# A change to a kernel

A Trainium2 kernel in Tile. Each change is traced through the code before it is run; then its result is given, and at the end why.

## The inputs

From the reference program:

~~~python
D_MODEL = 1024
BATCH = 1
SEQ = 512
DEPTH = 2
N_A_LAYERS = (DEPTH + 1) // 2
N_B_LAYERS = DEPTH - N_A_LAYERS
GDN_HEADS = 8
GDN_HEAD_DIM = 128
GDN_WIDTH = GDN_HEADS * GDN_HEAD_DIM
GDN_CONV = 4
GDN_CHUNK = 64
NSA_HEADS = 16
NSA_GROUPS = 4
NSA_HPG = NSA_HEADS // NSA_GROUPS
NSA_HEAD_DIM = 64
NSA_WIDTH = NSA_HEADS * NSA_HEAD_DIM
CMP_BLOCK = 32
CMP_STRIDE = 16
CMP_HIDDEN = 2 * NSA_HEAD_DIM
SEL_BLOCK = 64
TOP_N = 16
WINDOW = 512
Q_BLOCK = 128
N_BRANCHES = 3
N_KV_PARTS = 2 * N_BRANCHES
REL_BUCKETS = 32
REL_MAX_DIST = 128
MOE_GROUPS = 4
MOE_EXPERTS_PER_GROUP = 4
MOE_EXPERTS = MOE_GROUPS * MOE_EXPERTS_PER_GROUP
MOE_TOP_K = 2
MOE_HIDDEN = 256
DEEPNORM_ALPHA = (2 * DEPTH) ** 0.25
DEEPNORM_BETA = (8 * DEPTH) ** -0.25
LN_EPS = 1e-5
NORM_EPS = 1e-6
NEG_INF = -1e30
CHUNK = 64
EPS = 1e-6
NEG_INF_2 = -1e30
N_BRANCH = 3
BR_WIDTH = 512
SGU_BLOCK = 128
SGU_GROUPS = 8
SGU_GROUP_DIM = BR_WIDTH // SGU_GROUPS
MLA_HEADS = 8
MLA_NOPE = 64
MLA_ROPE = 32
MLA_V = 64
def setup_inputs(seed=0):
    out = dict(first_inputs(seed))
    for name, value in second_inputs(seed + 1).items():
        if name != "x":
            out[name + "_2"] = value
    return out
def setup_inputs(seed=0):
    import zlib
    import numpy as np
    out = dict(_drawn_inputs(seed))
    spreads = {}
    factors = {'gdn_norm_w': 6.586,
     'cmp_k_pos': 8.0,
     'cmp_v_pos': 2.831,
     'moe_b_grp': 3.454,
     'moe_b_rt': 6.01,
     'sgu_ln_b_2': 4.929,
     'mla_q_norm_g_2': 4.828,
     'mla_kv_norm_g_2': 3.101}
    for name, (base, spread) in spreads.items():
        noise = np.random.default_rng([zlib.crc32(name.encode()), seed]).standard_normal(out[name].shape)
        drawn = base * np.exp(spread * noise) if base else spread * noise
        out[name] = jnp.asarray(drawn.astype(out[name].dtype))
    for name, factor in factors.items():
        out[name] = (out[name] * factor).astype(out[name].dtype)
    return out
~~~

## The kernel

This version passes the check below. Parts that the changes do not touch are left out, as marked.

~~~python
import math
from contextlib import ExitStack, contextmanager
import ml_dtypes
import numpy as np
import concourse.bass as bass
import concourse.tile as tile
from concourse import mybir
from concourse._compat import with_exitstack
F32 = mybir.dt.float32
F32R = mybir.dt.float32r
BF = mybir.dt.bfloat16
I32 = mybir.dt.int32
# ... lines 13 to 17 left out
D = 1024
# ... lines 19 to 52 left out
class Net:
    def __init__(self, ctx, tc, I, out, dbg):
# ... lines 55 to 58 left out
        self.lnp = ctx.enter_context(tc.tile_pool(name="lnp", bufs=1))
# ... lines 60 to 186 left out
def gdn(net, xt, aside):
# ... lines 188 to 191 left out
    with ExitStack() as cx:
# ... lines 193 to 217 left out
        with ExitStack() as c1:
# ... lines 219 to 226 left out
            net.split(wabh, wabl, wab)
            XN = p1.tile([128, 32, 64], F32, name="XN")
            A67 = p1.tile([128, 32, 96], F32, name="A67")
            G.memset(XT, 0.0)
            G.memset(XN, 0.0)
            ab = net.psum("br")
            for k in range(8):
                net.mm3(ab[:16], wabh[:, k * 16:k * 16 + 16], wabl[:, k * 16:k * 16 + 16], xh[:, k], xl[:, k],
                        k == 0, k == 7)
            abs_ = p1.tile([16, T], F32, name="abs_")
            V.tensor_copy(abs_, ab[:16])
            tp = net.psum("tp", (128, 4, 128))
            for t in range(NT):
                PE.transpose(tp[:, t, :16], abs_[:, t * 128:t * 128 + 128], net.ident[:16, :16])
            v3 = lambda n: st[n].rearrange("p (t h) -> p t h", h=8)
            bc = lambda a: a.unsqueeze(1).to_broadcast([128, 4, 8])
            V.tensor_tensor(v3("g"), tp[:, :, 0:8], bc(row[:, 128:136]), op=OP.add)
            V.scalar_tensor_tensor(st["t0"], st["g"], -1.0, st["g"], op0=OP.mult, op1=OP.max)
            S.activation(v3("beta"), tp[:, :, 8:16], AF.Tanh, scale=0.5)
            S.activation(st["t0"], st["t0"], AF.Exp, scale=-1.0)
            ea = gp.tile([128, 8], F32, name="ea")
            S.activation(ea, row[:, 136:144], AF.Exp)
            S.activation(st["t0"], st["t0"], AF.Ln, bias=1.0)
            V.tensor_scalar(st["beta"], st["beta"], 0.5, 0.5, op0=OP.mult, op1=OP.add)
            V.scalar_tensor_tensor(st["g"], st["g"], 0.0, st["t0"], op0=OP.max, op1=OP.add)
            V.scalar_tensor_tensor(v3("g"), v3("g"), -1.0, bc(ea), op0=OP.mult, op1=OP.mult)
            gps = net.psum("br")
            PE.matmul(gps[:, :32], lhsT=net.c["triu"], rhs=st["g"], start=True, stop=True)
            V.tensor_copy(st["gc"], gps[:, :32])
            tg = net.psum("tp", (128, 4, 128))
            PE.transpose(tg[:32, 0], st["gc"], net.ident)
            gct = gp.tile([32, 128], F32, name="gct")
            V.tensor_copy(gct, tg[:32, 0])
            nc.scalar.dma_start(gcd.rearrange("t h s -> (t h) s"), gct)
            S.activation(st["eg"], st["gc"], AF.Exp)
            def conv_silu(c, ps, dst, eng):
                acc = pz.tile([128, T], F32, name="acc", tag="acc", bufs=2)
                th = pz.tile([128, T], F32, name="th", tag="th", bufs=2)
                S.activation(acc, ps, AF.Copy, scale=cw[:, c * 4 + 3:c * 4 + 4])
                for j in range(1, 4):
                    V.scalar_tensor_tensor(acc[:, j:], ps[:, :T - j], cw[:, c * 4 + 3 - j:c * 4 + 4 - j],
                                           acc[:, j:], op0=OP.mult, op1=OP.add)
                S.activation(th, acc, AF.Tanh, scale=0.5)
                if eng is V:
                    V.scalar_tensor_tensor(dst, th, 1.0, acc, op0=OP.add, op1=OP.mult)
                else:
                    S.activation(th, th, AF.Copy, bias=1.0)
                    G.tensor_tensor(dst, th, acc, op=OP.mult)
            sq = p1.tile([128, 128], F32, name="sq")
            def inv_norm(i, h, key, out):
                def evac(b, m, tp):
                    for t in range(NT):
                        S.activation(sq, tp[:, t], AF.Square, accum_out=st[key][:, t * 8 + h:t * 8 + h + 1])
                net.transpose_tile(lambda t: kq[:, h, i, t * 128:t * 128 + 128], NT, evac)
                V.tensor_scalar(st["t1"][:, h::8], st[key][:, h::8], 4e-6, None, op0=OP.add)
                net.rpow(out[:, h::8], st["t1"][:, h::8])
            def k_head(h):
                inv_norm(0, h, "ssk", st["abk"])
                c = lambda n: st[n][:, h::8]
                V.scalar_tensor_tensor(c("vb"), c("beta"), 0.5, c("abk"), op0=OP.mult, op1=OP.mult)
                V.tensor_tensor(c("abk"), c("abk"), c("abk"), op=OP.mult)
                V.tensor_tensor(c("abk"), c("abk"), c("beta"), op=OP.mult)
                V.scalar_tensor_tensor(c("nb"), c("abk"), -1.0, c("eg"), op0=OP.mult, op1=OP.mult)
                R = p1.tile([128, NT, 128], F32, name="R", tag="R", bufs=2)
                nc.scalar.dma_start(R, gcd[:, h].partition_broadcast(128))
                d1 = p1.tile([128, NT, 128], F32, name="d1", tag="d1", bufs=2)
                V.tensor_tensor(d1, c("gc").unsqueeze(2).to_broadcast([128, NT, 128]), R, op=OP.subtract)
                G.tensor_tensor(d1, d1, net.c["m_a"].unsqueeze(1).to_broadcast([128, NT, 128]), op=OP.add)
                S.activation(d1, d1, AF.Exp)
                A = p1.tile([128, NT, 128], F32, name="A", tag="A", bufs=2)
                kk = net.psum("br", (128, NT, 128))
                for t in range(NT):
                    ts = slice(t * 128, t * 128 + 128)
                    PE.matmul(kk[:, t], lhsT=kq[:, h, 0, ts], rhs=kq[:, h, 0, ts], start=True, stop=True)
                for t in range(NT):
                    V.scalar_tensor_tensor(A[:, t], kk[:, t], st["abk"][:, t * 8 + h:t * 8 + h + 1], d1[:, t],
                                           op0=OP.mult, op1=OP.mult)
                for b in range(4):
                    s = slice(b * 32, b * 32 + 32)
                    nc.scalar.dma_start(AD[b, :, h].rearrange("t r j -> r t j"), A[s, :, s])
# ... lines 307 to 318 stand in the diff
                V.tensor_scalar(c("rqs"), c("rqs"), 128.0 ** -0.5, None, op0=OP.mult)
                V.scalar_tensor_tensor(c("rq2"), c("rqs"), 1.0 / 128.0, c("rqs"), op0=OP.mult, op1=OP.mult)
# ... lines 321 to 330 stand in the diff
            nc.scalar.dma_start(AS, AD.rearrange("b t h r j -> (b t h) r j"))
            X = p1.tile([128, 32, 32], F32, name="X")
            G.memset(X, 0.0)
            G.memset(X.rearrange("p r c -> p (r c)")[:, ::33], 1.0)
            tmp = p1.tile([128, 256], F32, name="tmp")
            for j in range(31):
                n, m = 31 - j, j + 1
                tv = tmp[:, :n * m].rearrange("p (n m) -> p n m", m=m)
                V.tensor_tensor(tv, AS[:, j + 1:, j:j + 1].to_broadcast([128, n, m]),
                                X[:, j:j + 1, :m].to_broadcast([128, n, m]), op=OP.mult)
                V.tensor_tensor(X[:, j + 1:, :m], X[:, j + 1:, :m], tv, op=OP.subtract)
            Xt = AS
            V.tensor_copy(Xt, X.rearrange("p r c -> p c r"))
            nc.scalar.dma_start(XD.rearrange("b h r c -> (b h) r c"), X)
            nc.scalar.dma_start(XTD.rearrange("b h r c -> (b h) r c"), Xt)
            for b in range(4):
                s = slice(b * 32, b * 32 + 32)
                nc.scalar.dma_start(XT[s, :, s], XTD[b].rearrange("h r c -> r h c"))
# ... lines 349 to 355 stand in the diff
                p = net.psum("br", (128, 8, 32))
                for h in range(8):
                    th = t * 8 + h
                    for i in range(2):
                        a, b = slice(64 * i, 64 * i + 32), slice(64 * i + 32, 64 * i + 64)
                        PE.matmul(p[a, h], lhsT=A67[b, th, 64:96], rhs=XT[b, th, b], start=True, stop=True)
                for i in range(2):
                    a = slice(64 * i, 64 * i + 32)
                    net.copy(W6[a], p[a])
                p = net.psum("br", (128, 8, 32))
                for h in range(8):
                    th = t * 8 + h
                    for i in range(2):
                        a = slice(64 * i, 64 * i + 32)
                        PE.matmul(p[a, h], lhsT=XN[a, th, 0:32], rhs=W6[a, h], start=True, stop=True)
                    PE.matmul(p[32:64, h], lhsT=W6[0:32, h], rhs=XN[0:32, th, 0:32], start=True, stop=True)
                for i in range(2):
                    a, b = slice(64 * i, 64 * i + 32), slice(64 * i + 32, 64 * i + 64)
                    S.activation(XT[a, hs, b], p[a], AF.Copy, scale=-1.0)
                V.tensor_scalar(XN[32:64, hs, 0:32], p[32:64], -1.0, None, op0=OP.mult)
                W7 = p1.tile([64, 8, 64], F32, name="W7", tag="W7")
                p = net.psum("br", (128, 8, 64))
                for h in range(8):
                    th = t * 8 + h
                    PE.matmul(p[:64, h], lhsT=A67[64:128, th, 0:64], rhs=XT[64:128, th, 64:128], start=True, stop=True)
                net.copy(W7, p[:64])
                p = net.psum("br", (128, 8, 64))
                for h in range(8):
                    th = t * 8 + h
                    PE.matmul(p[:64, h], lhsT=XN[:64, th, 0:64], rhs=W7[:, h], start=True, stop=True)
                S.activation(XT[:64, hs, 64:128], p[:64], AF.Copy, scale=-1.0)
# ... lines 387 to 392 stand in the diff
                        c = st["vb"][:, t * 8 + m:t * 8 + m + 1]
                        if t % 2:
                            S.activation(vs[:, t], tp[:, t], AF.Copy, scale=c)
# ... lines 396 to 406 stand in the diff
            p3 = c2.enter_context(tc.tile_pool(name="gdn3", bufs=1))
            def prep(t):
                ts = slice(t * 128, t * 128 + 128)
                hs = slice(t * 8, t * 8 + 8)
                t2 = lambda n: p3.tile([128, 8, 128], F32, name=n, tag=n, bufs=2)
                R = t2("R")
                nc.sync.dma_start(R, gcd[t].rearrange("h s -> (h s)").partition_broadcast(128))
                d2 = t2("d2")
                for h in range(8):
                    V.scalar_tensor_tensor(d2[:, h], R[:, h], st["gc"][:, t * 8 + h:t * 8 + h + 1], net.c["m_b"],
                                           op0=OP.subtract, op1=OP.min)
                S.activation(d2, d2, AF.Exp)
                ek = p3.tile([128, 8], F32, name="ek", tag="ek", bufs=2)
                ed = p3.tile([128, 8], F32, name="ed", tag="ed", bufs=2)
                V.tensor_tensor(ek, R[:, :, 127], st["gc"][:, hs], op=OP.subtract)
                S.activation(ek, ek, AF.Exp)
                S.activation(ed, R[:, :, 127], AF.Exp)
                if t:
                    S.activation(R, R, AF.Exp)
                    V.tensor_tensor(R, kq[:, :, 1, ts], R, op=OP.mult)
                for b in range(2):
                    qk = net.psum("br")
                    for j in range(4):
                        h = b * 4 + j
                        PE.matmul(qk[:, j * 128:j * 128 + 128], lhsT=kq[:, h, 0, ts], rhs=kq[:, h, 1, ts], start=True, stop=True)
                    dv = d2[:, b * 4:b * 4 + 4].rearrange("p h c -> p (h c)")
                    V.tensor_tensor(dv, qk, dv, op=OP.mult)
                kd = None
                if t < NT - 1:
                    kd = t2("kd")
                    def k_evac(b, m, tp):
                        for j in range(m):
                            c = ek[:, b + j:b + j + 1]
                            if j % 2:
                                S.activation(kd[:, b + j], tp[:, j], AF.Copy, scale=c)
                            else:
                                V.tensor_scalar(kd[:, b + j], tp[:, j], c, None, op0=OP.mult)
                    net.transpose_tile(lambda h: kq[:, h, 0, ts], 8, k_evac)
                vp = t2("vp")
                nc.sync.dma_start(vp.rearrange("p h e -> p (h e)"), vd[ts])
                return R, d2, ed, kd, vp
            def state(t, R, d2, ed, kd, vp):
                so = p3.tile([128, 8], F32, name="so", tag="so", bufs=2)
                ops = []
                for b in range(2):
                    hb = slice(b * 4, b * 4 + 4)
                    ts = slice(t * 128, t * 128 + 128)
                    if t:
                        ks = net.psum()
                        for j in range(4):
                            PE.matmul(ks[:, j * 128:j * 128 + 128], lhsT=kq[:, b * 4 + j, 0, ts], rhs=St[:, b * 4 + j], start=True, stop=True)
                        for j in range(4):
                            h = b * 4 + j
                            V.scalar_tensor_tensor(vp[:, h], ks[:, j * 128:j * 128 + 128], st["nb"][:, t * 8 + h:t * 8 + h + 1],
                                                   vp[:, h], op0=OP.mult, op1=OP.add)
                    wp = net.psum()
                    for j in range(4):
                        h = b * 4 + j
                        PE.matmul(wp[:, j * 128:j * 128 + 128], lhsT=XT[:, t * 8 + h], rhs=vp[:, h], start=True, stop=True)
                    ws = p3.tile([128, 4, 128], F32, name="ws", tag="ws", bufs=2)
                    net.copy(ws.rearrange("p h e -> p (h e)"), wp)
                    op_ = net.psum("o", (128, 4, 128))
                    ops.append(op_)
                    for j in range(4):
                        h = b * 4 + j
                        if t:
                            PE.matmul(op_[:, j], lhsT=R[:, h], rhs=St[:, h], start=True, stop=False)
                        PE.matmul(op_[:, j], lhsT=d2[:, h], rhs=ws[:, j], start=not t, stop=True)
                    if t < NT - 1:
                        sp = net.psum("br")
                        for j in range(4):
                            PE.matmul(sp[:, j * 128:j * 128 + 128], lhsT=kd[:, b * 4 + j], rhs=ws[:, j], start=True, stop=True)
                        if t:
                            for j in range(4):
                                h = b * 4 + j
                                V.scalar_tensor_tensor(St[:, h], St[:, h], ed[:, h:h + 1], sp[:, j * 128:j * 128 + 128],
                                                       op0=OP.mult, op1=OP.add)
                        else:
                            net.copy(St[:, hb].rearrange("p h e -> p (h e)"), sp)
                    sq = p3.tile([128, 128], F32, name="sq", tag="sq")
# ... lines 487 to 515 left out
            for t in range(NT):
                ys.append(scaled(t, *state(t, *a)))
# ... lines 518 to 562 left out
def mix_out(net, l, chunks, yh, yl, resid, rp, done):
# ... lines 564 to 566 left out
    for t in range(NT):
        r = rp.tile([128, D], F32, name="r", tag="r", bufs=NT)
        nc.gpsimd.dma_start(r, resid(t))
        rt.append(r)
        stt.append(net.lnp.tile([128, 2, 6], F32, name="bst", tag="bst", bufs=4))
# ... lines 572 to 581 left out
class Moe:
    def __init__(self, net, cx, l):
        self.net, self.l, self.Y = net, l, net.Y
        nc, tc = net.nc, net.tc
        self.mp = mp = cx.enter_context(tc.tile_pool(name="moe", bufs=1))
# ... lines 587 to 603 left out
    def route(self, t, h):
# ... lines 605 to 616 left out
        self.h.append(h)
        if t == NT - 1:
            self.dispatch()
    def dispatch(self):
# ... lines 621 to 624 left out
        def s(*n, d=F32):
            name = f"q{len(self.small)}"
            self.small.append(name)
# ... lines 628 to 774 left out
    def experts(self):
# ... lines 776 to 789 left out
        def up(e, xh, xl, steps):
            pg = net.psum()
            for c in range(4):
# ... lines 793 to 795 left out
                if steps:
                    steps.pop(0)()
# ... lines 798 to 801 left out
        def down(e, hh, hl):
# ... lines 803 to 813 left out
            scat.append(sc)
        n = self.net.I[f"m_w{self.l}"].shape[0]
        with net.longer(*self.places()):
# ... lines 817 to 822 left out
            for e in range(n):
                steps = list(hs[e - 1][2]) if e else []
                if e < n - 1:
                    x.append(operand(e + 1, 8, "xe", self.xr[(e + 1) % XR]))
                    steps += x[e + 1][2]
                rows(e + XR)
                hs.append(up(e, *x[e][:2], steps))
# ... lines 830 to 833 left out
    def combine(self, done):
# ... lines 835 to 839 left out
        for t, r in enumerate(self.h):
            y = []
            for k in range(2):
                y.append(mp.tile([128, D], F32, name="yk", tag=("yo", "hT")[k], bufs=2))
# ... lines 844 to 874 left out
def _prep_nsa(i, a):
# ... lines 876 to 883 left out
    for n in "kv":
        w1.append(i[f"cmp_{n}_w1"].reshape(2, 8, 128, 128).transpose(0, 2, 1, 3).reshape(2, 128, RING))
        w2.append(i[f"cmp_{n}_w2"])
        p = i[f"cmp_{n}_pos"].T
        ps.append(np.concatenate([p, np.concatenate([p[:, 1:], np.zeros((64, 1), p.dtype)], 1)], 0))
# ... lines 889 to 947 left out
def nsa(net, xt):
# ... lines 949 to 952 left out
    with ExitStack() as cx:
# ... lines 954 to 964 left out
        with ExitStack() as c1:
# ... lines 966 to 975 left out
            for i in range(2):
# ... lines 977 to 980 left out
                Xs.append(X)
# ... lines 982 to 1020 left out
            def k_evac(m, ps):
                net.copy(kT[:, m], ps)
                if m % 2:
                    hids.append(compress(m // 2))
# ... lines 1025 to 1037 left out
        with ExitStack() as c2:
            p2 = c2.enter_context(tc.tile_pool(name="nsa2", bufs=1))
            oT = p2.tile([128, 8, T], F32, name="oT")
            def queries(g):
                qs = []
                def evac(m, ps):
                    for u in range(2):
# ... lines 1045 to 1048 left out
                        qs.append(q)
# ... lines 1050 to 1052 left out
            for g in range(4):
                qs = nq
                ks = []
                for i in range(2):
# ... lines 1057 to 1063 left out
                    ks.append((kh, kl))
# ... lines 1065 to 1093 left out
                for pr in range(2):
# ... lines 1095 to 1099 left out
                    for br in range(2):
                        kh, kl = ks[br]
                        PTs = []
                        for u in range(2):
# ... lines 1104 to 1108 left out
                            PTs.append(softmax_t(net, p2, score, tbs[u],
# ... lines 1110 to 1159 left out
class Second:
# ... lines 1161 to 1180 left out
    def run(self, done):
# ... lines 1182 to 1187 left out
        with ExitStack() as cx:
            bp = cx.enter_context(tc.tile_pool(name="sec", bufs=1))
# ... lines 1190 to 1198 left out
            def branch(n, p, y, emit, tag="br"):
                ths = []
                def g_evac(m, ps):
                    th = bp.tile([128, T], F32, name="gth", tag="th", bufs=2)
                    S.activation(th, ps, AF.Tanh, scale=0.5, bias=gb[:, n * 8 + 2 * p + m:n * 8 + 2 * p + m + 1])
                    ths.append(th)
# ... lines 1205 to 1209 left out
            vt = bp.tile([128, NT, T], F32, name="vt", tag="vt")
# ... lines 1211 to 1213 left out
            with ExitStack() as c0:
# ... lines 1215 to 1275 left out
                def keys(m):
# ... lines 1277 to 1285 left out
                    net.copy(vt[:, m], ps)
# ... lines 1287 to 1345 left out
            with ExitStack() as c2:
                ap = c2.enter_context(tc.tile_pool(name="att", bufs=1))
                def pv_pair(PTs, vt, p, i, yf):
                    o = net.psum()
                    for jt in range(NT):
                        for u_ in range(2):
                            h = 2 * p + u_
                            PE.matmul(o[u_ * 64:u_ * 64 + 64, jt * 128:], lhsT=vt[:, jt, h * 64:h * 64 + 64],
# ... lines 1354 to 1360 left out
                def banded(p):
                    ops = []
                    def evac(m, ps):
                        for u_ in range(2):
                            us = slice(u_ * 64, u_ * 64 + 64)
                            if m == 0:
# ... lines 1367 to 1369 left out
                                ops.append(a)
# ... lines 1371 to 1381 left out
                for p in range(4):
                    PTs = []
                    for u_ in range(2):
# ... lines 1385 to 1389 left out
                        PTs.append(softmax_t(net, ap, score, mask, scale=96 ** -0.5))
                    pv_pair(PTs, vt, p, 0, yf)
# ... lines 1392 to 1396 left out
                vt = bp.tile([128, NT, T], F32, name="vt", tag="vt")
                nc.sync.dma_start(vt, vd)
                yf = bp.tile([128, 4, T], F32, name="yf", tag="yf")
                for p in range(4):
# ... lines 1401 to 1403 left out
                    for u_ in range(2):
# ... lines 1405 to 1411 left out
                        PTs.append(softmax_t(net, ap, score, tb))
                    if p < 3:
                        nq = banded(p + 1)
                    pv_pair(PTs, vt, p, 1, yf)
# ... lines 1416 to 1419 left out
            with ExitStack() as c3:
                mp = c3.enter_context(tc.tile_pool(name="mrg", bufs=1))
# ... lines 1422 to 1435 left out
                for t in range(NT):
                    rt.append(mp.tile([128, D], F32, name="r", tag="r", bufs=NT))
                    sst.append(net.lnp.tile([128, 2], F32, name="ss2", tag="ss2", bufs=4))
# ... lines 1439 to 1521 left out
~~~

## The check

Each version is built for the chip and then run in the instruction-level simulator with its race detector on. The run must end, and the outputs must be finite and agree with the reference within bounds. A version can fail by a data race, a semaphore race, a deadlock, NaN or inf, wrong values, a read of memory that it has not written, or a refusal by the build. The simulator fills memory that was never written with NaN and refuses most reads of bytes that still belong to an earlier tile. Tile gives a tile its slot at its first write; tiles of one tag take their slots in the order in which the code first writes them, while other ready work may be reordered; a deadlock over slots is found when the kernel is built. The race detector takes semaphore waits and drains, with what follows from them, as order. Queue order serves between TensorE's matmuls and transposes, except in the row-tile case below; on another engine it does not order a compute instruction's write after an earlier compute instruction's read, whatever the distance. It also counts as data races, when nothing orders them, two engines on one PSUM bank and 32-partition quadrant, reads included; two matmuls from different row tiles of one tiling mode into one bank and quadrant; and two Pool instructions in which different Q7 cores both read or both write the same 16 partitions, the cores being counted from each operand's start partition. A wait on an engine's compute instruction covers its earlier compute instructions. Most reads of SBUF or PSUM bytes last written under another tensor's name are refused, padding included.

## Change 1, to the kernel above

~~~diff
--- before.py
+++ after.py
@@ -307,12 +307,15 @@
                 S.copy(A67[64:128, h::8, 0:64], A[64:128, :, 0:64])
                 G.tensor_copy(A67[32:64, h::8, 64:96], A[32:64, :, 0:32])
                 G.tensor_copy(A67[96:128, h::8, 64:96], A[96:128, :, 64:96])
+            late = []
+            def later(f, lag):
+                late.append(f)
+                while len(late) > lag:
+                    late.pop(0)()
             def k_evac(m, ps):
                 conv_silu(m, ps, kq[:, m, 0], V)
-                if m:
-                    k_head(m - 1)
+                later(lambda: k_head(m), 2)
             net.proj_t([w[j] for j in range(8)], xh, xl, k_evac)
-            k_head(7)
             def q_head(h):
                 inv_norm(1, h, "ssq", st["rqs"])
                 c = lambda n: st[n][:, h::8]
@@ -321,10 +324,10 @@
             def q_pairs(a, b):
                 def evac(m, ps):
                     conv_silu(8 + 2 * a + m, ps, kq[:, 2 * a + m, 1], G)
-                    if a + m:
-                        q_head(2 * a + m - 1)
+                    later(lambda: q_head(2 * a + m), 4)
                 net.proj_t([w[8 + j] for j in range(2 * a, 2 * b)], xh, xl, evac)
             q_pairs(0, 1)
+            later(lambda: None, 3)
             gate(0)
             gate(1)
             AS = p1.tile([128, 32, 32], F32, name="AS")
@@ -349,7 +352,6 @@
                 if b < 3:
                     nc.scalar.dma_start(XN[s, :, (b % 2) * 32:(b % 2) * 32 + 32], XD[b].rearrange("h r c -> r h c"))
             q_pairs(1, 4)
-            q_head(7)
             def invert(t):
                 hs = slice(t * 8, t * 8 + 8)
                 W6 = p1.tile([128, 8, 32], F32, name="W6", tag="W6")
@@ -387,6 +389,8 @@
             def v_evac(m, ps):
                 vt = p1.tile([128, T], F32, name="vt", tag="R", bufs=2)
                 conv_silu(16 + m, ps, vt, V)
+                later(lambda: v_head(m, vt), 1)
+            def v_head(m, vt):
                 vs = p1.tile([128, NT, 128], F32, name="vs", tag="d1", bufs=2)
                 def evac(b, n, tp):
                     for t in range(n):
@@ -396,11 +400,13 @@
                         else:
                             V.tensor_scalar(vs[:, t], tp[:, t], c, None, op0=OP.mult)
                 net.transpose_tile(lambda t: vt[:, t * 128:t * 128 + 128], NT, evac)
-                if m % 2:
-                    invert(m // 2)
+                if m in (3, 5, 7):
+                    invert(m // 2 - 1)
                 nc.scalar.dma_start(vd.rearrange("(t p) c -> p t c", p=128)[:, :, m * 128:m * 128 + 128], vs)
             net.proj_t([w[16 + j] for j in range(8)], xh, xl, v_evac)
+            late.pop()()
             gate(2)
+            invert(3)
             net.dump("kq", kq.rearrange("p a b c -> p (a b c)"))
         with ExitStack() as c2:
             net.phase(mm=2, tp=2, o=2, br=2)
~~~

### Trace

**Step 1. Hunks in order.**
- Hunk 1 adds the list `late` and the helper `later(f, lag)`. `k_evac` queues `k_head(m)` with lag 2, and the direct `k_head(m - 1)` and the closing `k_head(7)` go. It touches the tags R, d1 and A (bufs=2), PSUM "br" and "tp", DRAM `AD`, `A67` and `st`.
- Hunk 2 makes `q_pairs` queue `q_head(2 * a + m)` with lag 4. A `later(lambda: None, 3)` stands before `gate(0)`.
- Hunk 3 removes `q_head(7)` after `q_pairs(1, 4)`.
- Hunk 4 splits `v_evac`: the convolution stays, and `v_head(m, vt)` is queued with lag 1. It touches tags R and d1.
- Hunk 5 runs `invert(m // 2 - 1)` at m = 3, 5, 7, adds `late.pop()()` after the V projection, and puts `invert(3)` after `gate(2)`.

**Step 2. The queue during the K projection.** m=0 gives [k0]. m=1 gives [k0,k1], and `len(late) > lag` is 2 > 2, false. m=2 gives three entries and pops k0. m=5 pops k3. m=7 pops k5 and leaves [k6,k7]. Do the lambdas all see the last m? `m` is the parameter of `k_evac`, so every call has its own cell. `k_head(m)` therefore gets the index it was queued with. At k0, `kq[:, 0, 0]` was written by the `conv_silu` of m=0, two trips earlier.

**Step 3. Is every AD and A67 write traced before its reader?** After the K part, `q_pairs(0, 1)` covers j = 0, 1. It gives [k6,k7,q0] and then [k6,k7,q0,q1]. Four entries do not exceed lag 4, so nothing runs there. Then `later(lambda: None, 3)` makes five entries; k6 and k7 are popped, and the loop stops at [q0,q1,None]. Both `k_head(6)` and `k_head(7)` thus issue `nc.scalar.dma_start(AD[b, :, h]...)` before `nc.scalar.dma_start(AS, AD...)`. Without this line AS would have missed heads 6 and 7; with it all eight heads are written. The DMA queue alone would not order the DRAM read after the write, and the Trainium skill's DMA page asks for a completion wait. Since the writes are still traced before the read of the same tensor, the dependency they need can be recorded as it was for the earlier order.

**Step 4. The queue during the remaining Q heads.** `q_pairs(1, 4)` projects j = 2 to 7, so m = 0 to 5 and the head is 2+m. Adding q2 makes [q0,q1,None,q2]. q3 pops q0. q4 pops q1. q5 pops the None, whose call does nothing. q6 pops q2, and q7 pops q3. What remains is [q4,q5,q6,q7]. The removed `q_head(7)` must be covered elsewhere. In `v_evac(0)` the call `later(..., 1)` makes five entries and pops until one is left: q4, q5, q6 and q7 run, and [v0] stays. Every q head runs exactly once.

**Step 5. Does a q head run too late for a reader?** `q_head` reads `kq[:, h, 1, ...]` through `inv_norm`. It writes columns h::8 of `ssq`, `t1`, `rqs` and `rq2`. The printed code between uses none of these: `invert` reads A67, XT, XN and W tiles, and `v_head` reads `vb`. `vb` comes from `k_head`, and all of those were finished before `gate(0)`. The shared `st["t1"]` and `sq` are rewritten by each head. The writer and reader of `st["t1"]` stay adjacent within one `inv_norm`, nothing reads `sq`, and the order of k and q heads does not mix inside a head. No printed line overwrites the q half of `kq` after its convolution.

**Step 6. The longer life of vt against tag R, bufs=2.** The first writes under tag R are R0 to R7 from the k heads, then vt0, vt1 and so on. At `v_evac(0)`, vt0 takes the slot of R6, whose only printed reader is the `subtract` into d1 in `k_head(6)`. `v_evac(1)` writes vt1 in the slot of R7, then v0 is popped and transposes vt0. `v_evac(2)` writes vt2 in vt0's slot, and the reads of vt0 are already traced. A middle trip, m=4, holds vt3 and vt4 only. At m=7, vt6 and vt7 are live and v6 is popped. Two slots are just enough. The convolution of the next vt never needs a head that is traced after it, so no slot cycle forms. vs takes tag d1 only within `v_head`, after d1 of head 7, and its release needs only the store into `vd`.

**Step 7. Names inside v_head.** Both `m` and `vt` are parameters, and the lambda holds the locals of its own `v_evac` call. The inner `evac(b, n, tp)` uses `m` for the `vb` column, so head m gets its own scale. `v_head` is defined before `net.proj_t` is called. `late.pop()()` meets a list with the single entry v7, so popping from the end takes the right one.

**Step 8. Which inversions run?** v3 calls `invert(0)`, since 3 // 2 - 1 = 0. v5 calls `invert(1)`. v7 calls `invert(2)`, from `late.pop()()`. The direct call gives `invert(3)`. All of t = 0 to 3 occur once. Could `invert(3)` touch a closed pool? W6 and W7 come from p1, and `invert(3)` has the indentation of `gate(2)`, inside `c1` and before `with ExitStack() as c2`. XT is first read by `state` in c2, after all four. Each inversion touches only `hs = t*8..t*8+8`, so its order against V heads is immaterial to values.

**Step 9. PSUM.** Within a callback, `conv_silu` consumes `ps` first, then the queued head asks for "tp" or "br" in the nesting it had before. Four q heads in a row at `v_evac(0)` use "tp" one after another, each transpose followed by its own `evac`. No head leaves a bank open for a later callback. In `invert`, each "br" bank is copied out before dependent matmuls. `invert(3)` after `gate(2)` meets no printed open bank. The body of `gate` is left out, as are `proj_t` and the weight ring; the calls to them keep their order relative to one another.

**Step 10. Operands and space.** No new tile, shape or engine instruction appears. Every instruction is one of the old ones in another place, so operand rules and space totals are unchanged. `vd` columns of m=7 are written before `prep` reads `vd[ts]`: `late.pop()()` is traced before c2.

**Step 11. Weighing.** No fault has been found. The riskiest new access is the delayed transpose of `vt` while the next vt is written under tag R; `bufs=2` with lag 1 closes it. The second is AS reading AD for heads 6 and 7, closed by `later(lambda: None, 3)`. The remaining doubt lies in the unseen bodies of `gate` and `proj_t`. The forecast is that the version passes.

Verdict before the run: it passes the check (chance of passing: 91 in 100).

### Result

The version passed the check.

## Why change 1 passed

A near version produced NaN or inf:

~~~text
NonfiniteError: AD_176 has 32768 nan elements, 25%
~~~

From that version to this one:

~~~diff
--- before.py
+++ after.py
@@ -328,4 +328,5 @@
                 net.proj_t([w[8 + j] for j in range(2 * a, 2 * b)], xh, xl, evac)
             q_pairs(0, 1)
+            later(lambda: None, 3)
             gate(0)
             gate(1)
@@ -400,10 +401,11 @@
                             V.tensor_scalar(vs[:, t], tp[:, t], c, None, op0=OP.mult)
                 net.transpose_tile(lambda t: vt[:, t * 128:t * 128 + 128], NT, evac)
-                if m % 2:
-                    invert(m // 2)
+                if m in (3, 5, 7):
+                    invert(m // 2 - 1)
                 nc.scalar.dma_start(vd.rearrange("(t p) c -> p t c", p=128)[:, :, m * 128:m * 128 + 128], vs)
             net.proj_t([w[16 + j] for j in range(8)], xh, xl, v_evac)
-            later(lambda: None, 1)
+            late.pop()()
             gate(2)
+            invert(3)
             net.dump("kq", kq.rearrange("p a b c -> p (a b c)"))
         with ExitStack() as c2:
~~~

`k_head(h)` alone fills `AD[b, :, h]`, and `nc.scalar.dma_start(AS, AD.rearrange(...))` reads all eight heads. This is where the deferral could most easily have broken.

After the K projection, lag 2 leaves [k6,k7]. `q_pairs(0, 1)` adds q0 and q1, and four entries do not exceed lag 4, so nothing is popped. `later(lambda: None, 3)` makes five entries and pops k6 and k7, leaving [q0,q1,None]. The writes of all eight heads are thus traced before the load of AS.

The near version lacked that line, so at the load k6 and k7 were still queued. AD holds 4·4·8·32·32 = 131072 elements. Heads 6 and 7 are 2 of 8, which is 32768, or 25%, exactly as in the message `AD_176 has 32768 nan elements, 25%`. The fill of unwritten memory with NaN is stated by the check. The code decides the rest: Tile can only order a read after writes that the code has already traced. Running k6 and k7 later, in `q_pairs(1, 4)`, comes too late for AS.

The other long-lived value, `vt`, fits: with lag 1 at most two are live under tag R with `bufs=2`, and vt2 is first written after the reads of vt0 are traced.

On a chip. No chip run of this version is shown, and a pass in the simulator leaves that open.

The trace in hindsight. The forecast was right. Step 3 decided it: it ran the queue to [k6,k7,q0,q1], named heads 6 and 7 as what AS would have missed, and closed the read with `later(lambda: None, 3)`. The near run bears this out, with 2 of 8 heads.

Step 8 is false where it says "XT is first read by `state` in c2": `invert` reads it earlier, in `rhs=XT[b, th, b]` and `rhs=XT[64:128, th, 64:128]`. The conclusion stands, since each `invert(t)` reads only its own `th` entries and all four are traced before c2.

The pass settles for the simulator the doubt about the left-out bodies of `gate` and `proj_t`, which steps 9 and 11 left open.

To carry over. When calls are deferred through a queue with a lag, list the queue's contents at each bulk read of what those calls write, and check that every writer has been popped before the read is traced.
